# A change to a kernel

A Trainium2 kernel in Tile. Each change is traced through the code before it is run; then its result is given, and at the end why.

## The inputs

From the reference program:

~~~python
D_MODEL = 1024
BATCH = 1
SEQ = 1024
DEPTH = 1
DA_HEADS = 8
DA_HEAD_DIM = 64
DA_V_DIM = 2 * DA_HEAD_DIM
DA_QK_WIDTH = 2 * DA_HEADS * DA_HEAD_DIM
DA_WIDTH = DA_HEADS * DA_V_DIM
GLA_HEADS = 4
GLA_K_DIM = 128
GLA_V_DIM = 256
GLA_QK_WIDTH = GLA_HEADS * GLA_K_DIM
GLA_WIDTH = GLA_HEADS * GLA_V_DIM
GLA_GATE_RANK = 16
GLA_GATE_NORMALIZER = 16.0
GLA_CHUNK = 64
MIX_WIDTH = DA_WIDTH + GLA_WIDTH
Q_BLOCK = 128
NORM_EPS = 1e-6
IN_SPLITS = (DA_QK_WIDTH, DA_QK_WIDTH, DA_WIDTH, DA_WIDTH,
             GLA_QK_WIDTH, GLA_QK_WIDTH, GLA_WIDTH, GLA_WIDTH, GLA_GATE_RANK)
IN_WIDTH = sum(IN_SPLITS)
kernel_name = "hymba_diffattn_gla_sandwich"
_drawn_inputs = setup_inputs
def setup_inputs(seed: int = 0) -> dict:
    key = jax.random.key(seed)
    ks = jax.random.split(key, 14)
    f32 = jnp.float32
    L = DEPTH
    return {
        "x": jax.random.normal(ks[0], (BATCH, SEQ, D_MODEL), f32),
        "pre_norm_g": 1.0 + 0.02 * jax.random.normal(ks[1], (L, D_MODEL), f32),
        "post_norm_g": 1.0 + 0.02 * jax.random.normal(ks[2], (L, D_MODEL), f32),
        "w_in": jax.random.normal(ks[3], (L, D_MODEL, IN_WIDTH), f32) * D_MODEL ** -0.5,
        "w_gk_up": jax.random.normal(ks[4], (L, GLA_GATE_RANK, GLA_QK_WIDTH), f32) * GLA_GATE_RANK ** -0.5,
        "b_gk": 0.01 * jax.random.normal(ks[5], (L, GLA_QK_WIDTH), f32),
        "lambda_q1": 0.1 * jax.random.normal(ks[6], (L, DA_HEAD_DIM), f32),
        "lambda_k1": 0.1 * jax.random.normal(ks[7], (L, DA_HEAD_DIM), f32),
        "lambda_q2": 0.1 * jax.random.normal(ks[8], (L, DA_HEAD_DIM), f32),
        "lambda_k2": 0.1 * jax.random.normal(ks[9], (L, DA_HEAD_DIM), f32),
        "attn_subln_g": 1.0 + 0.02 * jax.random.normal(ks[10], (L, DA_V_DIM), f32),
        "gla_norm_g": 1.0 + 0.02 * jax.random.normal(ks[11], (L, GLA_V_DIM), f32),
        "w_out": jax.random.normal(ks[12], (L, MIX_WIDTH, D_MODEL), f32) * MIX_WIDTH ** -0.5,
    }
def setup_inputs(seed=0):
    import zlib
    import numpy as np
    out = dict(_drawn_inputs(seed))
    spreads = {}
    factors = {'post_norm_g': 3.944,
     'b_gk': 8.0,
     'lambda_q1': 4.685,
     'lambda_k2': 8.0,
     'attn_subln_g': 5.6,
     'gla_norm_g': 5.111}
    for name, (base, spread) in spreads.items():
        noise = np.random.default_rng([zlib.crc32(name.encode()), seed]).standard_normal(out[name].shape)
        drawn = base * np.exp(spread * noise) if base else spread * noise
        out[name] = __import__('jax').numpy.asarray(drawn.astype(out[name].dtype))
    for name, factor in factors.items():
        out[name] = (out[name] * factor).astype(out[name].dtype)
    return out
~~~

## The kernel

This version passes the check below.

~~~python
from contextlib import ExitStack
import concourse.bass as bass
import concourse.tile as tile
from concourse import mybir
from concourse.masks import make_identity
from concourse._compat import with_exitstack
F32 = mybir.dt.float32
F32R = mybir.dt.float32r
AF = mybir.ActivationFunctionType
ALU = mybir.AluOpType
PSUM = bass.MemoryType.PSUM
P = 128
S = 1024
D = 1024
NT = S // P
KT = D // P
HB = 4
DA_HEADS = 8
GLA_HEADS = 4
EPS = 1e-6
BIG = 1e30
LAM_INIT = 0.2
QA, KA, VA, GA, QB, KB, VB, GB, GKL = 0, 1024, 2048, 3072, 4096, 4608, 5120, 6144, 7168
GK_RANK = 16
QSCALE = 128.0 ** -0.5
@with_exitstack
def hymba_kernel(
    ctx: ExitStack,
    tc: tile.TileContext,
    x: bass.AP,
    pre_norm_g: bass.AP,
    post_norm_g: bass.AP,
    w_in: bass.AP,
    w_gk_up: bass.AP,
    b_gk: bass.AP,
    lambda_q1: bass.AP,
    lambda_k1: bass.AP,
    lambda_q2: bass.AP,
    lambda_k2: bass.AP,
    attn_subln_g: bass.AP,
    gla_norm_g: bass.AP,
    w_out: bass.AP,
    out: bass.AP,
):
    nc = tc.nc
    act, dve, pool, pe, sp = nc.scalar, nc.vector, nc.gpsimd, nc.tensor, nc.sync
    def fp(t):
        return t.bitcast(F32)
    def cols(half):
        return slice(half * 512, half * 512 + 512)
    const = ctx.enter_context(tc.tile_pool(name="const", bufs=1))
    pre_g = const.tile([P, KT], F32, name="pre_g")
    ident = const.tile([P, P], F32, name="ident")
    make_identity(nc, ident)
    eps_t = const.tile([P, 1], F32, name="eps_t")
    pool.memset(eps_t, EPS)
    ones = const.tile([P, P], F32R, name="ones")
    pool.memset(fp(ones), 1.0)
    NZ = 512
    maskt = const.tile([P, NZ + P], F32, name="maskt")
    pool.memset(maskt, 0.0)
    pool.affine_select(
        maskt[:, NZ:], maskt[:, NZ:], [[-1, P]], ALU.is_ge, BIG, base=0, channel_multiplier=1
    )
    act.preload_act_table_set("natural_log_exp_and_others")
    dsteps = [const.tile([P, NT], F32, name=f"dstep{g}") for g in range(GLA_HEADS)]
    bgk = const.tile([P, GLA_HEADS], F32, name="bgk")
    sub_g = const.tile([P, 1], F32, name="sub_g")
    gla_g = const.tile([P, 2], F32, name="gla_g")
    lam = const.tile([P, 1], F32, name="lam")
    lams = const.tile([P, 2], F32, name="lams")
    qk_d = {
        n: [tc.dram_tile([2, 2, 64, S], F32, name=f"{n}{h}_d") for h in range(DA_HEADS)]
        for n in "qk"
    }
    v_d = [tc.dram_tile([2, P, NT, P], F32, name=f"v{h}_d") for h in range(DA_HEADS)]
    g_d = [tc.dram_tile([P, S], F32, name=f"g{h}_d") for h in range(DA_HEADS)]
    gq_d = [tc.dram_tile([3, P, S], F32, name=f"gq{g}_d") for g in range(GLA_HEADS)]
    gv_d = [tc.dram_tile([2, P, NT, P], F32, name=f"gv{g}_d") for g in range(GLA_HEADS)]
    gg_d = [tc.dram_tile([2, P, S], F32, name=f"gg{g}_d") for g in range(GLA_HEADS)]
    mixd = tc.dram_tile([2 * D, S], F32, name="mixd")
    yd = [[tc.dram_tile([P, 512], F32, name=f"y{st}{dh}_d") for dh in range(2)] for st in range(NT)]
    psum = ctx.enter_context(tc.tile_pool(name="psum", bufs=1, space=PSUM))
    def bank(i, shape, name):
        return psum.tile(shape, F32, tag=f"b{i}", name=name)
    def mm(*a, **k):
        tc.keep_in_program_order(pe.matmul(*a, **k))
    def tr(dst, src):
        tc.keep_in_program_order(pe.transpose(dst, src, ident))
    hpool_cm = tc.tile_pool(name="hpool", bufs=1, side="right")
    hpool = hpool_cm.__enter__()
    H = {}
    def block(n):
        if n not in H:
            H[n] = [
                hpool.tile([P, HB, 512], F32R, tag=f"{n}_{part}", name=f"{n}_{part}")
                for part in ("hi", "lo")
            ]
        return H[n]
    for n in ("h11", "h12"):
        block(n)
    ap_cm = tc.tile_pool(name="ap", bufs=1)
    ap = ap_cm.__enter__()
    def t2k(tag, bufs, name, dt=F32, shape=(P, 512)):
        return ap.tile(list(shape), dt, tag=tag, name=name, bufs=bufs)
    def t_c(name):
        return t2k("c", 4, name)
    def t_st(name, dt=F32):
        return t2k("st", 4, name, dt)
    pairs = [("VB", g, VB + 256 * g) for g in range(4)]
    pairs += [("QB", 0, QB), ("KB", 0, KB), ("GB", 0, GB), ("GB", 1, GB + 256)]
    pairs += [("QB", 2, QB + 256), ("KB", 2, KB + 256), ("GB", 2, GB + 512), ("GB", 3, GB + 768)]
    for h in range(0, DA_HEADS, 2):
        pairs += [("VA", h, VA + h * P), ("KA", h, KA + h * P), ("QA", h, QA + h * P)]
    pairs += [("GA", h, GA + h * P) for h in range(0, DA_HEADS, 2)]
    raws = {}
    def load_raw(p):
        if p < len(pairs) and p not in raws:
            c0 = pairs[p][2]
            raws[p] = []
            for kh in range(2):
                r = ap.tile([P, HB, 256], F32, tag="raw", name="w_raw", bufs=4)
                rows = slice(kh * 512, kh * 512 + 512)
                sp.dma_start(r, w_in[0, rows, c0 : c0 + 256].rearrange("(k p) c -> p k c", p=P))
                raws[p].append(r)
    order = []
    for p in range(len(pairs)):
        order.append((p, 1))
        if p:
            order.append((p - 1, 3))
        order += [(p, i) for i in (2, 5, 6, 4, 7)]
    order.append((len(pairs) - 1, 3))
    order.remove((1, 1)), order.remove((1, 2))
    order[2:2] = [(1, 1), (1, 2)]
    ts, ws = {}, {}
    def prepare(i):
        if i >= len(order) or i in ws:
            return
        p, n = order[i]
        load_raw(p)
        load_raw(p + 1)
        top, bot = raws[p]
        b11, b12 = top[:, :, :P], top[:, :, P:]
        b21, b22 = bot[:, :, :P], bot[:, :, P:]
        def t(m, eng, a, b):
            ts[p, m] = ap.tile([P, HB, P], F32, tag="T", name=f"t{m}", bufs=3)
            eng.tensor_tensor(ts[p, m], a, b, ALU.subtract)
        if n == 5:
            t(1, dve, b12, b11)
        if n == 6:
            t(2, dve, b22, ts[p, 1])
        if n == 4:
            t(4, pool, b21, ts[p, 2])
        if n == 7:
            t(3, pool, b22, b12)
        src = {1: b11, 2: b21, 3: b22}.get(n)
        if src is None:
            src = ts[p, {5: 1, 6: 2, 4: 4, 7: 3}[n]]
        w = ap.tile([P, 2, HB, P], F32R, tag="ring", name="w", bufs=6)
        act.copy(w[:, 0], src)
        dve.tensor_tensor(w[:, 1], src, fp(w[:, 0]), ALU.subtract)
        ws[i] = w
    LEFT = {1: "h11", 2: "h12", 3: "s4", 4: "h22", 5: "s1", 6: "s2", 7: "s3"}
    def multiply(i, ps, start):
        hi, lo = H[LEFT[order[i][1]]]
        w = ws.pop(i)
        for j, (a, b) in enumerate(((0, hi), (1, hi), (0, lo))):
            for k in range(HB):
                mm(
                    ps, w[:, a, k, :], b[:, k, :],
                    start=(start and j == 0 and k == 0), stop=(j == 2 and k == HB - 1),
                    skip_group_check=not start,
                )
    later = []
    def after(steps, fn):
        later.append([steps, fn])
    def tick():
        for item in list(later):
            item[0] -= 1
            if item[0] <= 0:
                later.remove(item)
                item[1]()
    def turned(c, sink):
        def go():
            pt = bank(6 + go_n[0] % 2, [P, 4, P], "vtr")
            go_n[0] += 1
            for i in range(4):
                tr(pt[:, i, :], c[:, i * P : (i + 1) * P])
            sink(pt)
        after(2, go)
    go_n = [0]
    decs = {}
    def take(kind, n, half, unit, c):
        cs = cols(half)
        if kind in ("QA", "KA"):
            h = n + unit
            st = ap.tile([P, 2, 512], F32R, tag="st", name="qk_st", bufs=2)
            scale = -0.125 if kind == "QA" else 1.0
            act.activation(st[:, 0], c, AF.Copy, scale=scale)
            dve.scalar_tensor_tensor(st[:, 1], c, scale, fp(st[:, 0]), ALU.mult, ALU.subtract)
            d = qk_d["q" if kind == "QA" else "k"][h]
            for m in range(2):
                rows = slice(64 * m, 64 * m + 64)
                sp.dma_start(d[m, :, :, cs].rearrange("t p s -> p t s"), fp(st[rows]))
        elif kind == "VA":
            def sink(pt):
                st = ap.tile([P, 2, 4, P], F32R, tag="st", name="v_st", bufs=2)
                act.copy(st[:, 0], pt)
                dve.tensor_tensor(st[:, 1], pt, fp(st[:, 0]), ALU.subtract)
                for t in range(2):
                    sp.dma_start(v_d[n + unit][t, :, half * 4 : half * 4 + 4, :], fp(st[:, t]))
            turned(c, sink)
        elif kind == "VB":
            def sink(pt):
                st = ap.tile([P, 4, P], F32, tag="st", name="gv_st", bufs=2)
                act.copy(st, pt)
                sp.dma_start(gv_d[n][unit, :, half * 4 : half * 4 + 4, :], st)
            turned(c, sink)
        elif kind in ("GA", "GB"):
            g = ap.tile([P, 512], F32, tag="st", name="g_st", bufs=2)
            act.activation(g, c, AF.Exp, scale=-1.0)
            act.activation(g, g, AF.Ln, bias=1.0)
            act.activation(g, g, AF.Exp, scale=-1.0)
            dve.tensor_tensor(g, c, g, ALU.mult)
            d = g_d[n + unit] if kind == "GA" else gg_d[n][unit]
            sp.dma_start(d[:, cs], g)
        elif kind == "QB":
            g = n + unit
            e_q, _ = decs[g]
            q = ap.tile([P, 2, 512], F32, tag="st", name="gq_st", bufs=2)
            dve.scalar_tensor_tensor(q[:, 0], c, QSCALE, e_q[:, cs], ALU.mult, ALU.mult)
            pool.tensor_tensor(
                q[:, 1].rearrange("p (n i) -> p n i", i=P),
                q[:, 0].rearrange("p (n i) -> p n i", i=P),
                dsteps[g][:, half * 4 : half * 4 + 4].unsqueeze(2).to_broadcast([P, 4, P]),
                ALU.mult,
            )
            sp.dma_start(gq_d[g][0:2, :, cs].rearrange("t p s -> p t s"), q)
        else:
            g = n + unit
            k = ap.tile([P, 512], F32, tag="st", name="gk_st", bufs=2)
            pool.tensor_tensor(k, c, decs[g][1][:, cs], ALU.mult)
            sp.dma_start(gq_d[g][2, :, cs], k)
    sums = {}
    def step(i):
        p, n = order[i]
        kind, m, _ = pairs[p]
        def snap(k, ps):
            b[k] = t2k("s", 2, "s")
            act.copy(b[k], ps)
        if n == 1:
            sums[p] = {"x": bank(p % 2, [P, 512], "x")}
        b = sums[p]
        if n in (2, 4):
            b["y"] = bank(2 + p % 2, [P, 512], "y")
        if n == 5:
            b["z"] = bank(4 + p % 2, [P, 512], "z")
        ps = b[{1: "x", 2: "y", 5: "z", 6: "x", 4: "y", 7: "x", 3: "z"}[n]]
        multiply(i, ps, n not in (6, 7, 3))
        def done(half, unit, p0, p1):
            c = t_c("c")
            dve.tensor_tensor(c, p0, p1, ALU.add)
            take(kind, m, half, unit, c)
        if n == 1:
            snap("s1", ps)
        elif n == 2:
            done(0, 0, ps, b["s1"])
        elif n == 6:
            snap("s2", ps)
        elif n == 7:
            snap("s3", ps)
            done(1, 1, b["z"], b["s3"])
            done(1, 0, b["y"], b["s3"])
        elif n == 3:
            done(0, 1, ps, b["s2"])
        tick()
    dec_n = [0]
    def t_dec(name):
        return ap.tile([P, S], F32, tag="dec", name=name, bufs=4)
    xs, x2 = [], []
    def load_x(st):
        if st < 4:
            if st % 2 == 0:
                tag = ("s4_hi", "s4_lo")[st // 2]
                x2.append(hpool.tile([P, 2, D], F32, tag=tag, name="x2"))
            xt = x2[-1][:, st % 2, :]
        else:
            xt = t_dec("xt")
        sp.dma_start(xt, x[0, st * P : (st + 1) * P, :])
        xs.append(xt)
    def norm_x(st):
        xt = xs[st]
        ssq = const.tile([P, 4], F32, tag="ssq", name="ssq", bufs=4)
        junk = hpool.tile([P, D], F32, tag=("s2_hi", "s2_lo")[st % 2], name="junk")
        act.activation(junk, xt, AF.Square, accum_out=ssq[:, 0:1])
        rstd(nc, ssq, D, eps_t, xt)
    for st in range(4):
        load_x(st)
    sp.dma_start(pre_g, pre_norm_g[0].rearrange("(k p) -> p k", p=P))
    load_raw(0)
    for st in range(4, 8):
        load_x(st)
    gkl = ap.tile([P, S], F32R, tag="gkl", name="gkl")
    keep = ap.tile([P, 512], F32, tag="keep", name="keep")
    up = ap.tile([P, 512], F32R, tag="up", name="up")
    wl = const.tile([P, KT, GK_RANK], F32, name="wl")
    sp.dma_start(wl, w_in[0, :, GKL : GKL + GK_RANK].rearrange("(k p) c -> p k c", p=P))
    load_raw(1)
    for st in range(4):
        norm_x(st)
    def put(ps, k, dst, j):
        hi, lo = dst
        act.activation(hi[:, j], ps, AF.Copy, scale=pre_g[:, k : k + 1])
        dve.scalar_tensor_tensor(
            lo[:, j], ps, pre_g[:, k : k + 1], fp(hi[:, j]), ALU.mult, ALU.subtract
        )
    def turn(ps, half, k):
        for i in range(4):
            tr(ps[:, i * P : (i + 1) * P], xs[half * 4 + i][:, k * P : (k + 1) * P])
    ps = [bank(k, [P, 512], "xT") for k in range(KT)]
    for i in range(4):
        for k in range(KT):
            tr(ps[k][:, i * P : (i + 1) * P], xs[i][:, k * P : (k + 1) * P])
    for k in range(KT):
        put(ps[k], k, H["h11" if k < HB else "h12"], k % HB)
    for st in range(4, 8):
        norm_x(st)
    for i in range(4):
        prepare(i)
    def parts(n, j, f):
        hi, lo = block(n)
        act.copy(hi[:, j], f)
        dve.tensor_tensor(lo[:, j], f, fp(hi[:, j]), ALU.subtract)
    def blocks(j):
        f = {}
        for n in ("h11", "h12"):
            f[n] = t2k("st" if n == "h11" else "T", 2 if n == "h11" else 3, n)
            pool.tensor_tensor(f[n], fp(H[n][0][:, j]), fp(H[n][1][:, j]), ALU.add)
        for n, k in (("h21", j), ("h22", j + HB)):
            ps = bank(6 + (n == "h22"), [P, 512], "xT")
            turn(ps, 1, k)
            f[n] = t2k("c" if n == "h21" else "T", 4 if n == "h21" else 3, n)
            act.activation(f[n], ps, AF.Copy, scale=pre_g[:, k : k + 1])
        parts("h22", j, f["h22"])
        s1 = t2k("c", 4, "s1")
        dve.tensor_tensor(s1, f["h21"], f["h22"], ALU.add)
        parts("s1", j, s1)
        s3 = f["h21"]
        pool.tensor_tensor(s3, f["h11"], f["h21"], ALU.subtract)
        parts("s3", j, s3)
        dve.tensor_tensor(s1, s1, f["h11"], ALU.subtract)
        parts("s2", j, s1)
        pool.tensor_tensor(f["h12"], f["h12"], s1, ALU.subtract)
        return lambda: parts("s4", j, f["h12"])
    ends = []
    for j in range(HB):
        ends.append(blocks(j))
        step(j)
        prepare(j + 4)
    for f in ends:
        f()
    rest = iter(range(4, len(order)))
    made = [4]
    def go(n):
        for _ in range(n):
            i = next(rest, None)
            if i is None:
                return
            made[0] = i + 1
            for a in range(4):
                prepare(i + a)
            step(i)
    def low_rank():
        R = GK_RANK
        pool.memset(keep, 1.0)
        pool.memset(keep.rearrange("p (c i) -> p c i", i=64)[:, :, 0:1], 0.0)
        gk_up = t_c("gk_up")[:R]
        sp.dma_start(gk_up, w_gk_up[0])
        wl2 = ap.tile([P, KT + HB, 64], F32R, tag="dec", name="wl2", bufs=4)
        wd = const.tile([P, HB, R], F32, name="wd")
        pool.memset(fp(wl2), 0.0)
        dve.tensor_tensor(wd, wl[:, HB:], wl[:, :HB], ALU.subtract)
        for dst, src in ((wl2[:, :KT], wl), (wl2[:, KT:], wd)):
            dve.tensor_copy(dst[:, :, :R], src)
            dve.tensor_tensor(dst[:, :, 32 : 32 + R], src, fp(dst[:, :, :R]), ALU.subtract)
        pool.memset(fp(gkl), 0.0)
        pool.memset(fp(up), 0.0)
        dve.tensor_copy(up[0:R], gk_up)
        dve.tensor_copy(up[32 : 32 + R], gk_up)
        dve.tensor_tensor(up[64 : 64 + R], gk_up, fp(up[0:R]), ALU.subtract)
        dve.tensor_tensor(up[96 : 96 + R], gk_up, fp(up[0:R]), ALU.subtract)
        for half in range(2):
            cs = cols(half)
            ps = bank(6 + half, [P, 512], "gkl_ps")
            terms = ((0, "h11"), (HB, "h12")) if half == 0 else ((0, "s1"), (KT, "h22"))
            for part in range(2):
                for o, n in terms:
                    for k in range(HB):
                        mm(
                            ps[:64], wl2[:, o + k, :], H[n][part][:, k, :],
                            start=(part == 0 and o == 0 and k == 0),
                            stop=(part == 1 and o != 0 and k == HB - 1),
                        )
            low = t_c("low")[:R]
            act.copy(low, ps[32 : 32 + R])
            dve.tensor_tensor(low, low, ps[:R], ALU.add)
            dve.tensor_copy(gkl[0:R, cs], low)
            dve.tensor_copy(gkl[64 : 64 + R, cs], low)
            dve.tensor_tensor(gkl[32 : 32 + R, cs], low, fp(gkl[0:R, cs]), ALU.subtract)
            dve.tensor_tensor(gkl[96 : 96 + R, cs], low, fp(gkl[0:R, cs]), ALU.subtract)
            go(1)
    def decay(g):
        b, t = t_dec("b"), t_dec("t")
        for half in range(2):
            cs = cols(half)
            ps = bank(6 + half, [P, 512], "gk")
            mm(ps, up[:, g * P : (g + 1) * P], gkl[:, cs], start=True, stop=True)
            act.activation(t[:, cs], ps, AF.Abs, bias=bgk[:, g : g + 1])
            dve.tensor_scalar(b[:, cs], ps, bgk[:, g : g + 1], 0.0, ALU.add, ALU.min)
        act.activation(t, t, AF.Exp, scale=-1.0)
        act.activation(t, t, AF.Ln, bias=1.0)
        pool.tensor_tensor(t, b, t, ALU.subtract)
        for half in range(2):
            cs = cols(half)
            dve.tensor_tensor_scan(b[:, cs], keep, t[:, cs], 0.0, ALU.mult, ALU.add)
        b4 = b.rearrange("p (n c i) -> p n c i", c=2, i=64)
        dstep = dsteps[g]
        last = const.tile([P, NT, 2], F32, tag="last", name="last", bufs=2)
        dve.tensor_copy(last, b4[:, :, :, 63])
        dve.tensor_tensor(
            b4[:, :, 0, :], b4[:, :, 0, :],
            last[:, :, 0:1].to_broadcast([P, NT, 64]), ALU.subtract,
        )
        dve.tensor_copy(dstep[:, 0:1], last[:, 0, 0:1])
        dve.tensor_tensor(dstep[:, 1:], last[:, 1:, 0], last[:, :-1, 1], ALU.add)
        act.activation(dstep, dstep, AF.Exp, scale=1.0 / 16)
        act.activation(t, b, AF.Exp, scale=-1.0 / 16)
        act.activation(b, b, AF.Exp, scale=1.0 / 16)
        decs[g] = b, t
    go(4)
    sp.dma_start(bgk, b_gk[0].rearrange("(t p) -> p t", p=P))
    low_rank()
    go(3)
    decay(0)
    go(3)
    decay(1)
    sp.dma_start(sub_g, attn_subln_g[0].rearrange("(p o) -> p o", o=1))
    dve.tensor_scalar(sub_g, sub_g, 1.0 - LAM_INIT, None, ALU.mult)
    sp.dma_start(gla_g, gla_norm_g[0].rearrange("(t p) -> p t", p=P))
    lam4 = t_c("lam4").rearrange("p (a b) -> p a b", b=128)[:, :, :64]
    for i, src in enumerate((lambda_q1, lambda_k1, lambda_q2, lambda_k2)):
        sp.dma_start(lam4[:, i, :], src[0:1, :].to_broadcast([P, 64]))
    for i in range(2):
        dve.tensor_tensor(lam4[:, 2 * i, :], lam4[:, 2 * i, :], lam4[:, 2 * i + 1, :], ALU.mult)
        dve.tensor_reduce(lams[:, i : i + 1], lam4[:, 2 * i, :], mybir.AxisListType.X, ALU.add)
    act.activation(lams, lams, AF.Exp)
    dve.tensor_tensor(lam, lams[:, 0:1], lams[:, 1:2], ALU.subtract)
    dve.tensor_scalar(lam, lam, LAM_INIT, None, ALU.add)
    go(order.index((6, 2)) - made[0])
    go(2)
    decay(2)
    go(3)
    decay(3)
    go(len(order))
    for _ in range(4):
        tick()
    ap_cm.__exit__(None, None, None)
    hpool_cm.__exit__(None, None, None)
    def weave(main, fill, m_all, f_all):
        m = f = 0.0
        main, fill = iter(main), iter(fill)
        more = [True, True]
        while more[0] or more[1]:
            if more[0] and (not more[1] or m / m_all <= f / f_all):
                c = next(main, None)
                more[0] = c is not None
                m += c or 0.0
            else:
                c = next(fill, None)
                more[1] = c is not None
                f += c or 0.0
    def chain(*streams):
        for st in streams:
            yield from st
    smp_cm = tc.tile_pool(name="sm", bufs=1, reuse_waits="tile")
    smp = smp_cm.__enter__()
    pp = ctx.enter_context(tc.tile_pool(name="pp", bufs=1, side="right", reuse_waits="tile"))
    last_mix = []
    def mean_square(os, p):
        sq = p.tile([P, 512], F32, tag="r", name="sq", bufs=1)
        sq_hi = p.tile([P, 512], F32R, tag="sq_hi", name="sq_hi", bufs=1)
        sq_lo = p.tile([P, 512], F32R, tag="sq_lo", name="sq_lo", bufs=1)
        pool.tensor_tensor(sq, os[0], os[0], ALU.mult)
        for o in os[1:]:
            sq2 = p.tile([P, 512], F32, tag="sq2", name="sq2", bufs=1)
            act.activation(sq2, o, AF.Square)
            pool.tensor_tensor(sq, sq, sq2, ALU.add)
        act.copy(sq_hi, sq)
        pool.tensor_tensor(sq_lo, sq, fp(sq_hi), ALU.subtract)
        return sq_hi, sq_lo
    def spread(sq, b):
        ms = bank(b, [P, 512], "ms")
        mm(ms, ones, sq[0], start=True, stop=False)
        yield 0.22
        mm(ms, ones, sq[1], start=False, stop=True)
        return ms
    def parts_of(n):
        n = max(n, 256)
        if n <= 512:
            return [(0, n)]
        if n < 768:
            return [(0, n - 256), (n - 256, n)]
        return [(0, 512), (512, n)]
    def load_head(h):
        q, k, ks = (
            [smp.tile([P, S], F32R, tag=f"{n}{m}", name=f"{n}{m}") for m in range(2)]
            for n in ("q", "k", "ks")
        )
        for m in range(2):
            sp.dma_start(fp(q[m]), qk_d["q"][h][m].rearrange("t p s -> (t p) s"))
            sp.dma_start(fp(k[m]), qk_d["k"][h][m].rearrange("t p s -> (t p) s"))
            for t in range(2):
                sp.dma_start(fp(ks[m][64 * t : 64 * t + 64]), qk_d["k"][h][m, 1 - t])
        v = [smp.tile([P, NT, P], F32R, tag=f"v{t}", name=f"v{t}", bufs=2) for t in range(2)]
        for t in range(2):
            sp.dma_start(fp(v[t]), v_d[h][t])
        gate = smp.tile([P, S], F32, tag="gate", name="gate", bufs=1)
        sp.dma_start(gate, g_d[h])
        return q, k, ks, v, gate
    n_sc, n_tr = [0], [0]
    def sc_bank(name, shape):
        n_sc[0] += 1
        return bank(n_sc[0] % 2, shape, name)
    def tr_bank(name, shape):
        n_tr[0] += 1
        return bank(6 + n_tr[0] % 2, shape, name)
    def scores(qb, cur, w):
        q, k, ks = cur[:3]
        n = (qb + 1) * P
        qc = slice(qb * P, (qb + 1) * P)
        st = smp.tile([P, 6], F32, tag="stt", name="stt", bufs=4)
        p0 = pp.tile([P, n + P * (qb % 2 == 0)], F32, tag=f"p0_{qb}", name="p0", bufs=1)
        p1 = smp.tile([P, S], F32, tag="p1", name="p1", bufs=2)
        if qb % 2 == 0:
            pool.memset(p0[:, n:], 0.0)
        for m, p in enumerate((p0, p1)):
            parts = parts_of(n)
            for i, (a, b) in enumerate(parts):
                sc = sc_bank("sc", [P, 512])
                mm(sc[:, : b - a], q[m][:, qc], k[m][:, a:b], start=True, stop=False)
                mm(sc[:, : b - a], q[m][:, qc], ks[m][:, a:b], start=False, stop=True)
                e = min(b, n)
                last = i == len(parts) - 1
                dve.tensor_tensor_reduce(
                    p[:, a:e], sc[:, : e - a],
                    maskt[:, NZ + P - (e - a) :] if last else maskt[:, : e - a],
                    1.0, 3e38 if i == 0 else st[:, 4 + m : 5 + m], ALU.add, ALU.min,
                    st[:, m : m + 1] if last else st[:, 4 + m : 5 + m],
                )
                if last:
                    act.activation(
                        p[:, :n], p[:, :n], AF.Exp, bias=st[:, m : m + 1], scale=-1.0,
                        accum_out=st[:, 2 + m : 3 + m],
                    )
                if last and m:
                    dve.reciprocal(st[:, 4:6], st[:, 2:4])
                    dve.tensor_tensor(st[:, 5:6], st[:, 5:6], lam, ALU.mult)
                    pool.tensor_scalar(
                        p1[:, :n], p1[:, :n], st[:, 5:6], 1.0, ALU.mult, ALU.mult
                    )
                    dve.scalar_tensor_tensor(
                        p0[:, :n], p0[:, :n], st[:, 4:5], p1[:, :n], ALU.mult, ALU.subtract
                    )
                    w[qb] = p0
                yield (b - a) * 2 * 0.000421 * 1.4
    def values(j, w, v, o):
        v_hi, v_lo = v
        po = bank(2, [P, 256], "po")
        def turn(g):
            pt = tr_bank("wtr", [P, 2, 256])
            for t in range(2):
                kt = 2 * g + t
                for i in range(2):
                    tr(pt[:, t, i * P : (i + 1) * P], w[2 * j + i][:, kt * P : (kt + 1) * P])
            hi = smp.tile([P, 2, 256], F32R, tag="wt_hi", name="wt_hi", bufs=3)
            lo = smp.tile([P, 2, 256], F32R, tag="wt_lo", name="wt_lo", bufs=3)
            act.copy(hi, pt)
            dve.tensor_tensor(lo, pt, fp(hi), ALU.subtract)
            return hi, lo
        def times(g, wt):
            hi, lo = wt
            for t in range(2):
                kt = 2 * g + t
                for i, (a, b) in enumerate(((v_hi, hi), (v_lo, hi), (v_hi, lo))):
                    mm(
                        po, a[:, kt, :], b[:, t, :],
                        start=(kt == 0 and i == 0), stop=(kt == 2 * j + 1 and i == 2),
                    )
        ready = []
        for g in range(j + 1):
            ready.append((g, turn(g)))
            yield 0.45 * 0.6
            if len(ready) > 1:
                times(*ready.pop(0))
                yield 0.68 * 0.6
        if j == 0:
            yield None
        times(*ready.pop(0))
        act.copy(o[:, j * 256 : j * 256 + 256], po)
        yield 0.68 * 0.6
    def attn_norm(h, half, o, gate, mix):
        cs = cols(half)
        sq = mean_square([o[:, cs]], smp)
        yield 0.0
        yield 2.0
        n_tr[0] += 1
        ms = yield from spread(sq, 6 + n_tr[0] % 2)
        r = smp.tile([P, 512], F32, tag="r", name="r", bufs=1)
        act.activation(r, ms, AF.Ln, bias=eps_t, scale=1.0 / P)
        act.activation(r, r, AF.Exp, scale=-0.5)
        dve.scalar_tensor_tensor(r, o[:, cs], sub_g, r, ALU.mult, ALU.mult)
        pool.tensor_tensor(mix[:, cs], r, gate[:, cs], ALU.mult)
        if half == 0:
            if h < DA_HEADS - 1:
                sp.dma_start(mixd[h * P : (h + 1) * P, :], mix)
            else:
                last_mix.append(mix)
        yield 0.43
    def mingle(a, b):
        a, b = iter(a), iter(b)
        for c in a:
            yield c
            c = next(b, None)
            if c is not None:
                yield c
        yield from b
    def attention_all():
        carry = iter(())
        tails = {}
        nxt = load_head(0)
        for h in range(DA_HEADS):
            cur = nxt
            v, gate = cur[3], cur[4]
            o = smp.tile([P, S], F32, tag="o", name="o", bufs=1)
            mix = pp.tile([P, S], F32, tag="mix", name="mix", bufs=2)
            w = {}
            yield from scores(7, cur, w)
            yield from mingle(scores(6, cur, w), carry)
            yield from scores(5, cur, w)
            yield from scores(4, cur, w)
            yield from mingle(
                values(3, w, v, o), chain(*(scores(qb, cur, w) for qb in (3, 2, 1, 0)))
            )
            if h + 1 < DA_HEADS:
                nxt = load_head(h + 1)
            yield from values(2, w, v, o)
            yield from mingle(values(1, w, v, o), attn_norm(h, 1, o, gate, mix))
            tail = values(0, w, v, o)
            yield from iter(tail.__next__, None)
            carry = chain(tail, attn_norm(h, 0, o, gate, mix))
        yield from carry
    glp_cm = tc.tile_pool(name="gl", bufs=1, side="right", reuse_waits="tile")
    glp = glp_cm.__enter__()
    def gla(g):
        q, qd, k = (glp.tile([P, S], F32, tag=n, name=n) for n in ("gq", "gqd", "gk"))
        v = [glp.tile([P, NT, P], F32, tag=f"gv{t}", name=f"gv{t}") for t in range(2)]
        gates = [glp.tile([P, S], F32, tag=f"gg{t}", name=f"gg{t}") for t in range(2)]
        sp.dma_start(k, gq_d[g][2])
        sp.dma_start(q, gq_d[g][0])
        for t in range(2):
            sp.dma_start(v[t], gv_d[g][t])
        sp.dma_start(qd, gq_d[g][1])
        for t in range(2):
            sp.dma_start(gates[t], gg_d[g][t])
        o = glp.tile([P, 2, S], F32, tag="go", name="go")
        dstep = dsteps[g]
        made = {}
        def inner(half):
            pa = bank(3, [P, 4, P], "pa")
            for i in range(4):
                c = slice((half * 4 + i) * P, (half * 4 + i + 1) * P)
                mm(pa[:, i, :], k[:, c], q[:, c], start=True, stop=True)
            a = glp.tile([P, 4, P], F32, tag="ga", name="ga", bufs=2)
            act.copy(a, pa)
            pool.affine_select(
                a, a, [[0, 4], [1, P]], ALU.is_ge, 0.0, base=0, channel_multiplier=-1
            )
            yield 0.85
            pk = bank(4, [P, 4, P], "pk")
            for i in range(4):
                c = slice((half * 4 + i) * P, (half * 4 + i + 1) * P)
                tr(pk[:, i, :], k[:, c])
            kn = glp.tile([P, 4, P], F32, tag="gkn", name="gkn", bufs=2)
            act.copy(kn, pk)
            made[half] = a, kn
            yield 0.45
        yield from inner(0)
        u = None
        for n in range(NT):
            half, i = divmod(n, 4)
            if n == 2:
                yield from inner(1)
            a, kn = made[half]
            c = slice(n * P, n * P + P)
            if n % 2 == 0:
                po = bank(5, [P, 2, 2, P], "gpo")
            u1 = u
            if n < NT - 1:
                kv = bank(3 if n % 2 else 4, [P, 256], "kv")
                for t in range(2):
                    mm(
                        kv[:, t * P : (t + 1) * P], kn[:, i, :], v[t][:, n, :],
                        start=True, stop=True,
                    )
                u = glp.tile([P, 256], F32, tag="gu", name="gu", bufs=3)
                if u1 is None:
                    dve.tensor_copy(u, kv)
                else:
                    dve.scalar_tensor_tensor(
                        u, u1, dstep[:, n : n + 1], kv, ALU.mult, ALU.add
                    )
                yield 0.43
            for t in range(2):
                oc = po[:, n % 2, t, :]
                mm(oc, v[t][:, n, :], a[:, i, :], start=True, stop=(u1 is None))
                if u1 is not None:
                    mm(oc, u1[:, t * P : (t + 1) * P], qd[:, c], start=False, stop=True)
            if n % 2:
                to = o[:, :, (n - 1) * P : (n + 1) * P].rearrange("p t (c i) -> p c t i", i=P)
                act.copy(to, po)
            yield 0.86
        mix = [glp.tile([P, S], F32, tag=f"gmix{t}", name="gmix") for t in range(2)]
        for half in range(2):
            cs = cols(half)
            sq = mean_square([o[:, t, cs] for t in range(2)], glp)
            yield 2.0
            ms = yield from spread(sq, 5)
            r = glp.tile([P, 512], F32, tag="r", name="r", bufs=1)
            act.activation(r, ms, AF.Ln, bias=eps_t, scale=1.0 / 256)
            act.activation(r, r, AF.Exp, scale=-0.5)
            for t in range(2):
                dve.scalar_tensor_tensor(
                    o[:, t, cs], o[:, t, cs], gla_g[:, t : t + 1], r, ALU.mult, ALU.mult
                )
                pool.tensor_tensor(mix[t][:, cs], o[:, t, cs], gates[t][:, cs], ALU.mult)
            yield 0.43
        for t in range(2):
            e = D + g * 256 + t * P
            sp.dma_start(mixd[e : e + P, :], mix[t])
    md = mixd.rearrange("(e p) s -> p e s", p=P)
    wop = []
    def out_weights(es):
        got = {}
        for e in es:
            raw = wop[0].tile([P, D], F32, tag="m_raw", name="wo_raw", bufs=2)
            sp.dma_start(raw, w_out[0, e * P : (e + 1) * P, :])
            hi = wop[0].tile([P, D], F32R, tag=f"wo_hi{e % 8}", name="wo_hi", bufs=1)
            lo = wop[0].tile([P, D], F32R, tag=f"wo_lo{e % 8}", name="wo_lo", bufs=1)
            act.copy(hi, raw)
            dve.tensor_tensor(lo, raw, fp(hi), ALU.subtract)
            got[e] = hi, lo
        return got
    def mix_part(st, eh):
        rows = slice(st * P, (st + 1) * P)
        raw = wop[0].tile([P, 8, P], F32, tag="m_raw", name="m_raw", bufs=2)
        n = 8 if eh else 7
        sp.dma_start(raw[:, :n, :], md[:, eh * 8 : eh * 8 + n, rows])
        hi = wop[0].tile([P, 8, P], F32R, tag="m_hi", name="m_hi", bufs=2)
        lo = wop[0].tile([P, 8, P], F32R, tag="m_lo", name="m_lo", bufs=2)
        act.copy(hi[:, :n, :], raw[:, :n, :])
        dve.tensor_tensor(lo[:, :n, :], raw[:, :n, :], fp(hi[:, :n, :]), ALU.subtract)
        if n == 7:
            act.copy(hi[:, 7, :], last_mix[0][:, rows])
            dve.tensor_tensor(lo[:, 7, :], last_mix[0][:, rows], fp(hi[:, 7, :]), ALU.subtract)
        return hi, lo
    def times(ps, part, wo, eh, dh):
        mh, ml = part
        for e in range(8):
            hi, lo = wo[eh * 8 + e]
            for i, (a, b) in enumerate(((mh, hi), (ml, hi), (mh, lo))):
                mm(
                    ps, a[:, e, :], b[:, cols(dh)],
                    start=(e == 0 and i == 0), stop=(e == 7 and i == 2),
                )
            yield 0.69
    def gla_and_out():
        for g in range(GLA_HEADS):
            yield from gla(g)
        glp_cm.__exit__(None, None, None)
        wop.append(
            ctx.enter_context(
                tc.tile_pool(name="wop", bufs=1, side="right", reuse_waits="tile")
            )
        )
        wo = out_weights(range(8, 16))
        part = mix_part(0, 1)
        for st in range(NT):
            nxt = mix_part(st + 1, 1) if st + 1 < NT else None
            for dh in range(2):
                ps = bank(3 + (2 * st + dh) % 3, [P, 512], "ypart")
                yield from times(ps, part, wo, 1, dh)
                y = smp.tile([P, 512], F32, tag="yst", name="yst", bufs=1)
                act.copy(y, ps)
                sp.dma_start(yd[st][dh], y)
            part = nxt
    weave(attention_all(), gla_and_out(), 8 * 23.3, 4 * 19.0 + 16 * 5.6)
    smp_cm.__exit__(None, None, None)
    wo = out_weights(range(8))
    fin = ctx.enter_context(tc.tile_pool(name="fin", bufs=2, reuse_waits="tile"))
    post_g = fin.tile([P, D], F32, name="post_g", bufs=1)
    sp.dma_start(post_g, post_norm_g[0:1, :].to_broadcast([P, D]))
    part = mix_part(0, 0)
    for st in range(NT):
        rows = slice(st * P, (st + 1) * P)
        nxt = mix_part(st + 1, 0) if st + 1 < NT else None
        xt = fin.tile([P, D], F32, name="xt")
        yp = fin.tile([P, D], F32, name="yp")
        y = fin.tile([P, D], F32, name="y")
        ssq = fin.tile([P, 4], F32, name="ssq")
        sp.dma_start(xt, x[0, rows, :])
        for dh in range(2):
            sp.dma_start(yp[:, cols(dh)], yd[st][dh])
        for dh in range(2):
            cs = cols(dh)
            ps = bank((2 * st + dh) % 8, [P, 512], "yps")
            for _ in times(ps, part, wo, 0, dh):
                pass
            dve.tensor_tensor(yp[:, cs], ps, yp[:, cs], ALU.add)
            junk = fin.tile([P, 512], F32, name="junk")
            act.activation(junk, yp[:, cs], AF.Square, accum_out=ssq[:, 2 + dh : 3 + dh])
            dve.tensor_tensor(y[:, cs], yp[:, cs], post_g[:, cs], ALU.mult)
        part = nxt
        dve.tensor_tensor(ssq[:, 0:1], ssq[:, 2:3], ssq[:, 3:4], ALU.add)
        rstd(nc, ssq, D, eps_t)
        for dh in range(2):
            cs = cols(dh)
            dve.scalar_tensor_tensor(y[:, cs], y[:, cs], ssq[:, 1:2], xt[:, cs], ALU.mult, ALU.add)
            sp.dma_start(out[0, rows, cs], y[:, cs])
def rstd(nc, t, n, eps_t, x=None):
    nc.vector.tensor_scalar(t[:, 0:1], t[:, 0:1], 1.0 / n, EPS, ALU.mult, ALU.add)
    nc.scalar.activation(t[:, 1:2], t[:, 0:1], AF.Ln)
    nc.scalar.activation(t[:, 1:2], t[:, 1:2], AF.Exp, scale=-0.5)
    nc.vector.scalar_tensor_tensor(
        t[:, 2:3], t[:, 1:2], t[:, 1:2], t[:, 0:1], ALU.mult, ALU.mult
    )
    nc.vector.tensor_scalar(t[:, 2:3], t[:, 2:3], -0.5, 1.5, ALU.mult, ALU.add)
    if x is None:
        nc.vector.tensor_tensor(t[:, 1:2], t[:, 1:2], t[:, 2:3], ALU.mult)
    else:
        nc.vector.tensor_scalar(x, x, t[:, 1:2], t[:, 2:3], ALU.mult, ALU.mult)
_INS = [
    "x", "pre_norm_g", "post_norm_g", "w_in", "w_gk_up", "b_gk", "lambda_q1", "lambda_k1",
    "lambda_q2", "lambda_k2", "attn_subln_g", "gla_norm_g", "w_out",
]
_TC = {"schedule_with_timeline_sim": True}
_OUTS = [((1, 1024, 1024), "float32")]
def kernel(**inputs):
    import numpy as _np
    import concourse.bacc as _bacc
    import concourse.tile as _tile
    from concourse import mybir as _mybir
    from concourse.bass_utils import run_bass_kernel_spmd as _run
    nc = _bacc.Bacc("TRN2", target_bir_lowering=False, num_devices=1)
    arrays, args = {}, []
    for name in _INS:
        a = _np.ascontiguousarray(inputs[name])
        arrays[f"in_{name}_dram"] = a
        args.append(nc.dram_tensor(f"in_{name}_dram", a.shape, _mybir.dt.from_np(a.dtype), kind="ExternalInput").ap())
    for i, (shape, dtype) in enumerate(_OUTS):
        dt = _mybir.dt.from_np(_np.dtype(dtype))
        args.append(nc.dram_tensor(f"out_{i}_dram", shape, dt, kind="ExternalOutput").ap())
    with _tile.TileContext(nc, **_TC) as tc:
        hymba_kernel(tc, *args)
    r = _run(nc, [arrays], core_ids=[0])
    got = tuple(r.results[0][f"out_{i}_dram"] for i in range(len(_OUTS)))
    return got[0]
~~~

## The check

Each version is built for the chip and then run in the instruction-level simulator with its race detector on. The run must end, and the outputs must be finite and agree with the reference within bounds. A version can fail by a data race, a semaphore race, a deadlock, NaN or inf, wrong values, a read of memory that it has not written, or a refusal by the build. The simulator fills memory that was never written with NaN and refuses most reads of bytes that still belong to an earlier tile. Tile gives a tile its slot at its first write; tiles of one tag take their slots in the order in which the code first writes them, while other ready work may be reordered; a deadlock over slots is found when the kernel is built.

## Change 1, to the kernel above

~~~diff
--- before.py
+++ after.py
@@ -99,6 +99,7 @@
         return H[n]
     for n in ("h11", "h12"):
         block(n)
+    kp = ctx.enter_context(tc.tile_pool(name="kp", bufs=1))
     ap_cm = tc.tile_pool(name="ap", bufs=1)
     ap = ap_cm.__enter__()
     def t2k(tag, bufs, name, dt=F32, shape=(P, 512)):
@@ -276,7 +277,8 @@
         tick()
     dec_n = [0]
     def t_dec(name):
-        return ap.tile([P, S], F32, tag="dec", name=name, bufs=4)
+        dec_n[0] += 1
+        return kp.tile([P, S], F32, tag=("k0", "k1", "q0", "q1")[dec_n[0] % 4], name=name)
     xs, x2 = [], []
     def load_x(st):
         if st < 4:
@@ -300,9 +302,9 @@
     load_raw(0)
     for st in range(4, 8):
         load_x(st)
-    gkl = ap.tile([P, S], F32R, tag="gkl", name="gkl")
-    keep = ap.tile([P, 512], F32, tag="keep", name="keep")
-    up = ap.tile([P, 512], F32R, tag="up", name="up")
+    gkl = kp.tile([P, S], F32R, tag="ks0", name="gkl")
+    ku = kp.tile([P, 2, 512], F32R, tag="ks1", name="ku")
+    up, keep = ku[:, 0], fp(ku)[:, 1]
     wl = const.tile([P, KT, GK_RANK], F32, name="wl")
     sp.dma_start(wl, w_in[0, :, GKL : GKL + GK_RANK].rearrange("(k p) c -> p k c", p=P))
     load_raw(1)
@@ -354,9 +356,11 @@
         return lambda: parts("s4", j, f["h12"])
     ends = []
     for j in range(HB):
-        ends.append(blocks(j))
         step(j)
         prepare(j + 4)
+        if j:
+            ends.append(blocks(j - 1))
+    ends.append(blocks(HB - 1))
     for f in ends:
         f()
     rest = iter(range(4, len(order)))
@@ -376,7 +380,7 @@
         pool.memset(keep.rearrange("p (c i) -> p c i", i=64)[:, :, 0:1], 0.0)
         gk_up = t_c("gk_up")[:R]
         sp.dma_start(gk_up, w_gk_up[0])
-        wl2 = ap.tile([P, KT + HB, 64], F32R, tag="dec", name="wl2", bufs=4)
+        wl2 = kp.tile([P, KT + HB, 64], F32R, tag="q0", name="wl2")
         wd = const.tile([P, HB, R], F32, name="wd")
         pool.memset(fp(wl2), 0.0)
         dve.tensor_tensor(wd, wl[:, HB:], wl[:, :HB], ALU.subtract)
@@ -513,7 +517,7 @@
         return [(0, 512), (512, n)]
     def load_head(h):
         q, k, ks = (
-            [smp.tile([P, S], F32R, tag=f"{n}{m}", name=f"{n}{m}") for m in range(2)]
+            [kp.tile([P, S], F32R, tag=f"{n}{m}", name=f"{n}{m}") for m in range(2)]
             for n in ("q", "k", "ks")
         )
         for m in range(2):
@@ -659,12 +663,15 @@
             yield from iter(tail.__next__, None)
             carry = chain(tail, attn_norm(h, 0, o, gate, mix))
         yield from carry
+    w1p = ctx.enter_context(tc.tile_pool(name="w1p", bufs=1, side="right", reuse_waits="tile"))
     glp_cm = tc.tile_pool(name="gl", bufs=1, side="right", reuse_waits="tile")
     glp = glp_cm.__enter__()
+    norms = []
+    n_gn = [0]
     def gla(g):
         q, qd, k = (glp.tile([P, S], F32, tag=n, name=n) for n in ("gq", "gqd", "gk"))
         v = [glp.tile([P, NT, P], F32, tag=f"gv{t}", name=f"gv{t}") for t in range(2)]
-        gates = [glp.tile([P, S], F32, tag=f"gg{t}", name=f"gg{t}") for t in range(2)]
+        gates = [glp.tile([P, S], F32, tag=f"gg{t}", name=f"gg{t}", bufs=2) for t in range(2)]
         sp.dma_start(k, gq_d[g][2])
         sp.dma_start(q, gq_d[g][0])
         for t in range(2):
@@ -672,7 +679,7 @@
         sp.dma_start(qd, gq_d[g][1])
         for t in range(2):
             sp.dma_start(gates[t], gg_d[g][t])
-        o = glp.tile([P, 2, S], F32, tag="go", name="go")
+        o = glp.tile([P, 2, S], F32, tag="go", name="go", bufs=2)
         dstep = dsteps[g]
         made = {}
         def inner(half):
@@ -729,12 +736,17 @@
                 to = o[:, :, (n - 1) * P : (n + 1) * P].rearrange("p t (c i) -> p c t i", i=P)
                 act.copy(to, po)
             yield 0.86
-        mix = [glp.tile([P, S], F32, tag=f"gmix{t}", name="gmix") for t in range(2)]
+        norms.append(gla_norm(g, o, gates))
+    def gla_norm(g, o, gates):
         for half in range(2):
             cs = cols(half)
             sq = mean_square([o[:, t, cs] for t in range(2)], glp)
-            yield 2.0
-            ms = yield from spread(sq, 5)
+            for _ in range(5):
+                yield 0.0
+            n_gn[0] += 1
+            ms = bank(3 + n_gn[0] % 2, [P, 512], "gms")
+            for i in range(2):
+                mm(ms, ones, sq[i], start=(i == 0), stop=(i == 1))
             r = glp.tile([P, 512], F32, tag="r", name="r", bufs=1)
             act.activation(r, ms, AF.Ln, bias=eps_t, scale=1.0 / 256)
             act.activation(r, r, AF.Exp, scale=-0.5)
@@ -742,27 +754,28 @@
                 dve.scalar_tensor_tensor(
                     o[:, t, cs], o[:, t, cs], gla_g[:, t : t + 1], r, ALU.mult, ALU.mult
                 )
-                pool.tensor_tensor(mix[t][:, cs], o[:, t, cs], gates[t][:, cs], ALU.mult)
+                pool.tensor_tensor(gates[t][:, cs], o[:, t, cs], gates[t][:, cs], ALU.mult)
             yield 0.43
         for t in range(2):
             e = D + g * 256 + t * P
-            sp.dma_start(mixd[e : e + P, :], mix[t])
+            sp.dma_start(mixd[e : e + P, :], gates[t])
     md = mixd.rearrange("(e p) s -> p e s", p=P)
     wop = []
-    def out_weights(es):
-        got = {}
-        for e in es:
-            raw = wop[0].tile([P, D], F32, tag="m_raw", name="wo_raw", bufs=2)
-            sp.dma_start(raw, w_out[0, e * P : (e + 1) * P, :])
-            hi = wop[0].tile([P, D], F32R, tag=f"wo_hi{e % 8}", name="wo_hi", bufs=1)
-            lo = wop[0].tile([P, D], F32R, tag=f"wo_lo{e % 8}", name="wo_lo", bufs=1)
-            act.copy(hi, raw)
-            dve.tensor_tensor(lo, raw, fp(hi), ALU.subtract)
-            got[e] = hi, lo
-        return got
+    NW1 = 2
+    wo = {}
+    def out_weights(e):
+        wp = w1p if e % 8 < NW1 else wop[0]
+        raw = w1p.tile([P, D], F32, tag="m_raw", name="wo_raw", bufs=2)
+        sp.dma_start(raw, w_out[0, e * P : (e + 1) * P, :])
+        hi, lo = (
+            wp.tile([P, D], F32R, tag=f"wo_{n}{e % 8}", name=f"wo_{n}") for n in ("hi", "lo")
+        )
+        act.copy(hi, raw)
+        dve.tensor_tensor(lo, raw, fp(hi), ALU.subtract)
+        wo[e] = hi, lo
     def mix_part(st, eh):
         rows = slice(st * P, (st + 1) * P)
-        raw = wop[0].tile([P, 8, P], F32, tag="m_raw", name="m_raw", bufs=2)
+        raw = w1p.tile([P, 8, P], F32, tag="m_raw", name="m_raw", bufs=2)
         n = 8 if eh else 7
         sp.dma_start(raw[:, :n, :], md[:, eh * 8 : eh * 8 + n, rows])
         hi = wop[0].tile([P, 8, P], F32R, tag="m_hi", name="m_hi", bufs=2)
@@ -773,7 +786,7 @@
             act.copy(hi[:, 7, :], last_mix[0][:, rows])
             dve.tensor_tensor(lo[:, 7, :], last_mix[0][:, rows], fp(hi[:, 7, :]), ALU.subtract)
         return hi, lo
-    def times(ps, part, wo, eh, dh):
+    def times(ps, part, eh, dh):
         mh, ml = part
         for e in range(8):
             hi, lo = wo[eh * 8 + e]
@@ -784,28 +797,38 @@
                 )
             yield 0.69
     def gla_and_out():
+        yield 8.0
+        last = iter(())
         for g in range(GLA_HEADS):
-            yield from gla(g)
+            yield from mingle(gla(g), last)
+            last = norms.pop()
+            if g == 3:
+                for e in range(NW1):
+                    out_weights(8 + e)
+        yield from (2.0 * (c == 0.0) + c for c in last)
         glp_cm.__exit__(None, None, None)
         wop.append(
             ctx.enter_context(
                 tc.tile_pool(name="wop", bufs=1, side="right", reuse_waits="tile")
             )
         )
-        wo = out_weights(range(8, 16))
+        for e in range(8 + NW1, 16):
+            out_weights(e)
         part = mix_part(0, 1)
+        yield 6.0
         for st in range(NT):
             nxt = mix_part(st + 1, 1) if st + 1 < NT else None
             for dh in range(2):
                 ps = bank(3 + (2 * st + dh) % 3, [P, 512], "ypart")
-                yield from times(ps, part, wo, 1, dh)
+                yield from times(ps, part, 1, dh)
                 y = smp.tile([P, 512], F32, tag="yst", name="yst", bufs=1)
                 act.copy(y, ps)
                 sp.dma_start(yd[st][dh], y)
             part = nxt
-    weave(attention_all(), gla_and_out(), 8 * 23.3, 4 * 19.0 + 16 * 5.6)
+    weave(attention_all(), gla_and_out(), 8 * 23.3, 4 * 14.2 + 8 + 16 * 5.6 + 20)
     smp_cm.__exit__(None, None, None)
-    wo = out_weights(range(8))
+    for e in range(8):
+        out_weights(e)
     fin = ctx.enter_context(tc.tile_pool(name="fin", bufs=2, reuse_waits="tile"))
     post_g = fin.tile([P, D], F32, name="post_g", bufs=1)
     sp.dma_start(post_g, post_norm_g[0:1, :].to_broadcast([P, D]))
@@ -823,7 +846,7 @@
         for dh in range(2):
             cs = cols(dh)
             ps = bank((2 * st + dh) % 8, [P, 512], "yps")
-            for _ in times(ps, part, wo, 0, dh):
+            for _ in times(ps, part, 0, dh):
                 pass
             dve.tensor_tensor(yp[:, cs], ps, yp[:, cs], ALU.add)
             junk = fin.tile([P, 512], F32, name="junk")
~~~

### Trace

1. Hunks in order.
 - New left pool `kp`, opened before `ap`, kept by `ctx`.
 - `t_dec` rotates over `kp` tags k1, q0, q1, k0, one slot each.
 - `gkl` moves to tag ks0; `up` and `keep` become halves of `ku` [P,2,512] on ks1.
 - Prologue loop: `blocks(j - 1)` now follows `step(j)`; the last call follows the loop.
 - `wl2` moves to tag q0. `load_head` takes q/k/ks from `kp`.
 - `w1p` opens on the right between `pp` and `gl`; `gg*` and `go` get bufs=2.
 - `gla_norm` is split off, run beside the next head, with `gms` in banks 3/4; `gmix` is gone and the gates are overwritten.
 - `out_weights(e)` fills a shared dict `wo`, using `w1p` for e%8 < 2 and for `m_raw`.
 - `times` loses an argument; yields and weave totals change.

2. Pool nesting. Left: const, kp, ap; then kp, smp; then kp, fin. Right: hpool; then pp, w1p, gl; `glp_cm.__exit__` removes the top one and `wop` goes above `w1p`. The final `ctx` exits run fin, wop, w1p, pp, kp. Each side is last in, first out.

3. Space, first phase. Removed from `ap`: dec 4x4096, gkl 4096, keep 2048, up 2048 = 24576 bytes. Added in `kp`: six tags of 4096 = 24576 bytes. The total equals that of the passing version: hpool 14x8192 = 114688, ap plus kp 92160 (s 4096*... in full: s 4096, c 8192, st 8192, raw 16384, T 6144, ring 24576, kp 24576), and const.

4. Space, attention phase. smp without q/k/ks: v 16384, gate 4096, p1 8192, wt 12288, o 4096, r/sq_hi/sq_lo 6144, yst 2048, stt about 128 = 53376. pp: 20480 + 8192 = 28672. w1p: 8192 + 16384 = 24576. gl: q/qd/k 12288, gv 8192, gg 16384, go 16384, ga 4096, gkn 4096, gu 3072, r/sq_hi/sq_lo/sq2 8192 = 72704. With kp 24576 that is 203904, below the 114688 + 92160 = 206848 of step 3 beside the same const. Const is the same in both and that sum already fits, so this one does too. `wop` (12x4096 + 16384 = 65536) is below gl's 72704.

5. Do the single-slot tags in `kp` collide? `load_x(4..7)`: dec_n 1..4 gives k1, q0, q1, k0. `wl2` on q0 follows the last `turn` of `blocks(3)`. decay(0): b k1, t q0 (after `wl2`'s matmuls). decay(1): b q1, t k0. decay(2): k1, q0, which needs the takes of QB 0 and KB 0 for g=0 done. It is emitted after `go(order.index((6, 2)) - made[0])`; (5,3), KB 0's last product, precedes (6,2). decay(3): q1, k0 likewise releases g=1. Every release is emitted before the next writer.

6. Head loads. `load_head(0)` writes q0,k0,ks0 and q1,k1,ks1. Their last readers are `decs[2]`, `decs[3]` in QB 2/KB 2 takes, and `gkl`/`ku` in decay(3), all emitted before `go(len(order))` ends. Both 64-partition halves of each ks are written by the t loop, and both t planes fill q and k. Nothing is read unwritten.

7. `ku`. `pool.memset(keep, 1.0)` and the zero stripe fill half 1; `pool.memset(fp(up), 0.0)` fills half 0 before the four row copies. The matmul reads `up[:, g*P:(g+1)*P]` as F32R from half 0 and the scan reads half 1 as F32. They are disjoint and fully written.

8. Prologue order. `order` starts (0,1),(0,2),(1,1),(1,2),(0,5). Steps 0..3 read only h11/h12, complete after `put`. s1 is first read by step 4, after all `blocks`. No product reads a missing block.

9. Does the T tag (3 slots) now deadlock? First writes: ts1 (prepare 4), ts2 (prepare 5), h12_0, h22_0, ts4, h12_1, h22_1, ts3, then two per block. ts1 frees after ts2 and w4. ts2 frees only after ts4 is written, so ts4 needs h12_0 or h22_0 freed. h22_0 is read by `parts("h22")` and the s1 add only, so it frees. h12_1 and h22_1 then use slots freed by ts2 and ts4 (w6 needs ring slot w0, released by step 0). Later ones need h12_0's `parts("s4")`, emitted in `ends` but ready once its subtraction has run; s4's slots held x2, whose transposes precede `put`. The old order needed the same early run: h22_1 found h12_0, ts1 and h12_1 live, and ts1 was freed only by the later ts2. No loop among the slots.

10. Tag c (4 slots): C1, h21_0, s1_0, h21_1, s1_1, C2, and so on. C1's transposes come in step 2's tick, behind the `blocks(0)` turns and step 2's matmuls; C2's come in step 4, holding one slot while blocks 2 and 3 circulate in three. Banks 6/7: h21_0, h22_0, vtr on 6, then the next pair; each is drained by a copy whose target can get a slot. This closes too.

11. `gms` in banks 3/4 beside `pa`, `pk`, `kv`. Each of those is written and evacuated between two yields, and so is `gms`, so no accumulation is open across a switch. The Trainium skill's PSUM page says `first_mm` clears bits over the bank; nothing partial stands there. `po` in bank 5 is held across yields, but `gms` left bank 5.

12. Norm life. norm0 has 12 yields against about 19 in gla(1), and `mingle` drains it anyway. o and gates for g+2 reuse slots whose last reads (the norm, the mixd DMA) are already emitted. `sq`, then `r`, share one slot: `sq` is last read by the `sq_lo` subtraction, emitted first. The in-place gate product reads and writes the same elements. Head 3's norm is drained before gl closes, so mixd rows 1024..2047 are written before `mix_part(0, 1)`.

13. Output weights. e=8,9 come before `wop` exists, and the conditional picks `w1p`, so `wop[0]` is not evaluated. e=10..15 follow the append. The final e=0..7 reuse the tags of 8..15 after `weave` has emitted every eh=1 product. `m_raw` tiles are consumed at once. All `times` calls have the new signature, and `values` has its own local `times`.

14. Weave: all yields are numbers; `yield 0.0` is not None, so no stream ends early. The changed constants alter only interleaving.

15. Weighing: no fault found. The riskiest access is the T rotation around the moved `blocks`, closed by h22_0's release through `parts("h22", j, ...)` and the s1 add. Next is decay(2) over `decs[0]`, closed by the `go(order.index((6, 2)) ...)` line. The forecast is that the version passes.

Verdict before the run: it passes the check (chance of passing: 88 in 100).

### Result

The version passed the check. It also gave the right result on a Trainium2 chip.

## Why change 1 passed

A near version deadlocked:

~~~text
DeadlockException: Deadlock detected!
Tile wo_raw_7281 (needed by I-7282, InstDMACopy from kernel.py::765) is waiting for a slot of tag 'm_raw' of pool 'w1p' (bufs=2); all of that tag's slots are held by wo_raw_7269, wo_raw_7275.
Tile gg0_6024 (needed by I-6031, InstDMACopy from kernel.py::680) is waiting for a slot of tag 'gg0' (without tag= or offset=, a tile's tag is its name) of pool 'gl' (bufs=2); all of that tag's slots are held by gg0_5262, gg0_5635.
Tile gg1_6025 (needed by I-6032, InstDMACopy from kernel.py::680) is waiting for a slot of tag 'gg1' (without tag= or offset=, a tile's tag is its name) of pool 'gl' (bufs=2); all of that tag's slots are held by gg1_5263, gg1_5636.
[cut]
~~~

From that version to this one:

~~~diff
--- before.py
+++ after.py
@@ -668,4 +668,5 @@
     glp = glp_cm.__enter__()
     norms = []
+    n_gn = [0]
     def gla(g):
         q, qd, k = (glp.tile([P, S], F32, tag=n, name=n) for n in ("gq", "gqd", "gk"))
@@ -743,5 +744,8 @@
             for _ in range(5):
                 yield 0.0
-            ms = yield from spread(sq, 5)
+            n_gn[0] += 1
+            ms = bank(3 + n_gn[0] % 2, [P, 512], "gms")
+            for i in range(2):
+                mm(ms, ones, sq[i], start=(i == 0), stop=(i == 1))
             r = glp.tile([P, 512], F32, tag="r", name="r", bufs=1)
             act.activation(r, ms, AF.Ln, bias=eps_t, scale=1.0 / 256)
~~~

The riskiest edit runs a head's norm beside the next head's `gla`. All matmuls go through `tc.keep_in_program_order`, and each PSUM tag has one slot (code). A tile left unfinished across a yield must therefore not share its tag with a tile that the other stream writes before it is finished.

`ms = bank(3 + n_gn[0] % 2, [P, 512], "gms")` and the two `mm` calls with no yield between them keep this right. Banks 3 and 4 hold `pa`, `pk` and `kv`, each written and copied out between two yields.

The near version had `ms = yield from spread(sq, 5)`, and `spread` yields 0.22 between its matmuls. Counted through `mingle`, the second half's first `ms` matmul follows the 13th yield of `gla(1)` (n = 4, 0.43). Next come the `po` matmuls of n = 4 on the same tag `b5`, and only then the second `ms` matmul. `po` waits for `ms`'s slot, and `ms` can finish only behind `po`.

The printed message shows the effect: `gg0_6024` waits on `gg0_5262` and `gg0_5635`, likely the gates of heads 0 and 1, with head 0's norm stuck. The bank 5 pair is likely in the cut part; the `wo_raw` wait is likely downstream.

The kernel before the change was safe because the norm ran to its end inside its own head's `gla`, before the next head's first `po`.

The trace in hindsight. The forecast was right. Step 11 decided it: "`po` in bank 5 is held across yields, but `gms` left bank 5", and `gms` is written and evacuated between two yields. It did not spell out the yield inside `spread`.

Step 14 is false: "all yields are numbers". `values` has `yield None` at j == 0; `yield from iter(tail.__next__, None)` absorbs it, so no stream ends early.

The byte sums recount: 92160, 179328 + 24576 = 203904, and 65536. The yields recount to 12 and exactly 19. Step 15 ranked the T rotation above the bank move; the near run points to the bank. The pass settles the slot doubts of steps 5, 9 and 10 for the build.

To carry over. When two generators with program-ordered matmuls are interleaved over one-slot PSUM tags, list which tile of each is unfinished at every yield, including yields inside helpers. Check that the other stream writes no tile of that tag before it is finished.
